# A change to a kernel

A Trainium2 kernel in raw Bass. Each change is traced through the code before it is run; then its result is given, and at the end why.

## The inputs

From the reference program:

~~~python
D_MODEL = 1024
BATCH = 1
SEQ = 128
DEPTH = 2
DEC_BATCH = 1
DEC_SEQ = 512
PAST_LEN = 128
GRID_W = 64
HEAD_DIM = 64
ROPE_BASE = 10000.0
Q_BLOCK = 128
NORM_EPS = 1e-6
NEG_INF = -1e30
DA_HEADS = 4
DA_QK = 32
DA_V = 2 * DA_QK
NA_HEADS = 4
NA_WIN_R = 8
NA_WIN_C = 16
NA_QCOLS = 16
NA_KCOLS = 2 * NA_WIN_C
SW_HEADS = 4
SW_KV_HEADS = 2
SW_WINDOW = 128
SW_BLOCK = SW_WINDOW
MLA_HEADS = 4
MLA_Q_RANK = 256
MLA_KV_RANK = 128
MLA_NOPE = 64
MLA_ROPE = 32
MLA_V = 64
N_BRANCH = 4
BRANCH_WIDTH = D_MODEL // 4
N_EXPERTS = 16
EC_CAPACITY = 2
D_EXPERT = 1024
IN_SIZES = (
    DA_HEADS * 2 * DA_QK, DA_HEADS * 2 * DA_QK, DA_HEADS * DA_V,
    NA_HEADS * HEAD_DIM, NA_HEADS * HEAD_DIM, NA_HEADS * HEAD_DIM,
    SW_HEADS * HEAD_DIM, SW_KV_HEADS * HEAD_DIM, SW_KV_HEADS * HEAD_DIM,
    MLA_Q_RANK, MLA_KV_RANK, MLA_ROPE,
)
IN_DIM = sum(IN_SIZES)
kernel_name = "hybrid_diffusion_prefix_step"
~~~

The reference program's inputs, by name, type and shape:

~~~text
x_prompt: float32 [1, 128, 1024]
x_sample: float32 [1, 512, 1024]
cache_diff_k: float32 [1, 2, 128, 4, 64]
cache_diff_v: float32 [1, 2, 128, 4, 64]
cache_na_k: float32 [1, 2, 128, 4, 64]
cache_na_v: float32 [1, 2, 128, 4, 64]
cache_swa_k: float32 [1, 2, 128, 2, 64]
cache_swa_v: float32 [1, 2, 128, 2, 64]
cache_mla_ckv: float32 [1, 2, 128, 128]
cache_mla_kpe: float32 [1, 2, 128, 32]
c: float32 [1, 1024]
c_ctx: float32 [1024]
w_mod: float32 [2, 1024, 6144]
b_mod: float32 [2, 6144]
g_norm1: float32 [2, 1024]
g_norm2: float32 [2, 1024]
w_in: float32 [2, 1024, 2464]
da_lambda: float32 [2, 4, 32]
da_subln: float32 [2, 64]
na_rpb: float32 [2, 4, 15, 31]
sw_sink: float32 [2, 4]
mla_q_norm: float32 [2, 256]
mla_w_uq: float32 [2, 256, 384]
mla_kv_norm: float32 [2, 128]
mla_w_ukv: float32 [2, 128, 512]
w_gate: float32 [2, 1024, 4096]
w_branch: float32 [2, 4, 256, 1024]
w_out: float32 [2, 1024, 1024]
w_router: float32 [2, 1024, 16]
w_e_gate: float32 [2, 16, 1024, 1024]
w_e_up: float32 [2, 16, 1024, 1024]
w_e_down: float32 [2, 16, 1024, 1024]
g_final: float32 [1024]
~~~

## The kernel

This version passes the check below. Parts that the changes do not touch are left out, as marked.

~~~python
import math
from contextlib import ExitStack
import numpy as np
import concourse.bass as bass
from concourse import mybir
F32 = mybir.dt.float32
F32R = mybir.dt.float32r
U32 = mybir.dt.uint32
ALU = mybir.AluOpType
ACT = mybir.ActivationFunctionType
AX = mybir.AxisListType
D, L, P = 1024, 2, 128
NS, NP = 512, 128
T = (NS + NP) // P
TS = NS // P
KD = D // P
GRID_W, HEADS, HD, DQK = 64, 4, 64, 32
NOPE, ROPE_D = 64, 32
DM_ = NOPE + ROPE_D
QR, KVR = 256, 128
NE, DE, CAP_S, CAP_P = 16, 1024, 64, 16
CAP = CAP_S + CAP_P
EPS = 1e-6
IN_DIM = 2464
NEG = -1e30
LAM_INIT = [0.8 - 0.6 * math.exp(-0.3 * l) for l in range(L)]
NW = 512
KC = 2
# ... lines 29 to 34 stand in the diff
CH_DENSE = 6 * NQ + (NQ + 1) * N_GATE + 2 * NQ
CH_EXP = 6 * NQ
CH_GATE0 = 2 * NQ
LOOPED = NE // 2 - 1
CH_LAYER = CH_DENSE + NE * CH_EXP
N_CHUNKS = CH_MOD + L * CH_LAYER
W_IN = {"D": (2048, 416), "Aq": (0, 256), "Akv": (256, 512), "Bq": (768, 256), "Bkv": (1024, 512), "C": (1536, 512)}
GATES = [("D", 0), ("D", 1), ("A", 0), ("A", 1), ("B", 0), ("B", 1), ("C", 0), ("C", 1)]
BR_NO = {"A": 0, "B": 1, "C": 2, "D": 3}
STREAM = [("W", "D"), ("W", "Aq"), ("W", "Akv"), ("W", "Bq"), ("W", "Bkv"), ("G", 0), ("B", 0), ("G", 1), ("B", 1), ("W", "C"),
          ("G", 2), ("B", 2), ("G", 3), ("B", 3), ("G", 4), ("B", 4), ("G", 5), ("B", 5), ("G", 6), ("B", 6), ("G", 7), ("B", 7)]
CHUNKS_IN = {pc: 1 if pc[0] == "B" else NQ for pc in STREAM}
CHUNK0 = {pc: sum(CHUNKS_IN[x] for x in STREAM[:i]) for i, pc in enumerate(STREAM)}
CH_OUT = CH_DENSE - 2 * NQ
NEXT_W = W_IN["D"][1]
BLOCKS = [("D", 0), ("D", 1), ("D", 2), ("D", 3), ("A", 0), ("A", 1), ("B", 0), ("B", 1), ("C", 0), ("C", 1)]
# ... lines 51 to 73 left out
UNITS, N_PASS = plan_units()
N_UNIT = len(UNITS)
UNIT_OF = {p: i for i, u in enumerate(UNITS) for p in u["passes"]}
FIRST_UNIT = {bi: min(i for i, u in enumerate(UNITS) if u["bi"] == bi) for bi in range(len(BLOCKS))}
# ... lines 78 to 99 left out
def plan_steps():
    at = [[[], [], []] for _ in range(N_UNIT + 2)]
    def spread(items, s0, s1):
        weight = [W_IN[pc[1]][1] if pc[0] == "W" else NW for _, pc, _, _ in items]
        n, total, done = 3 * (s1 - s0 + 1), sum(weight), 0
        for it, w in zip(items, weight):
            slot = done * n // total
            at[s0 + slot // 3][slot % 3].append(it)
            done += w
    first = {br: FIRST_UNIT[BLOCKS.index((br, 0))] for br in "ABC"}
# ... lines 110 to 128 left out
def plan_uses():
    order = [x for name in ("D", "Aq", "Akv") for x in parts(("W", name))] + [("prep", 0, g) for g in range(4)]
    order += [x for step in AT for slot in step for x in slot] + TAIL
    use, freed, full, at, before, last, open_at = {}, {}, {}, {}, {}, [None, None], None
# ... lines 133 to 157 left out
    for i, x in enumerate(seq):
        if x[2] == T - 1:
# ... lines 160 to 162 left out
            else:
                rest.append(c)
    return use, at, before, freed, full, n, lows, rest
# ... lines 166 to 168 left out
def chunk_no(l, c):
    return CH_MOD + l * CH_LAYER + c
def width_of(g):
    c = (g - CH_MOD) % CH_LAYER
    if CH_MOD <= g < N_CHUNKS:
        for pc in STREAM:
            if pc[0] == "W" and CHUNK0[pc] <= c < CHUNK0[pc] + NQ:
                return W_IN[pc[1]][1]
    return NW
# ... lines 178 to 186 stand in the diff
                w_branch, w_out, w_router, w_e_gate, w_e_up, w_e_down, g_final,
                k_ident, k_rope, k_mask_na, k_mask_sw,
                y_prompt, y_sample, new_diff_k, new_diff_v, new_na_k, new_na_v, new_swa_k, new_swa_v,
                new_mla_ckv, new_mla_kpe):
    ctx = ExitStack()
    with ctx:
        def sb(name, shape, dt=F32):
            return ctx.enter_context(nc.sbuf_tensor(name, shape, dt))
        def sem(name):
            return ctx.enter_context(nc.semaphore(name))
        x_dram = nc.dram_tensor("x_resid", (T * P, D), F32, kind="Internal").ap()
        xn_dram = nc.dram_tensor("x_normed", (T * P, D), F32, kind="Internal").ap()
        mod_dram = nc.dram_tensor("mod_rows", (L, 2, 6 * D), F32, kind="Internal").ap()
        rpb_dram = nc.dram_tensor("rpb_padded", (L, HEADS * 15, 127), F32, kind="Internal").ap()
# ... lines 201 to 212 stand in the diff
        oT_at = nc.sbuf_base
        oTr = sb("oTr", [P, 2560])
        sig_at = nc.sbuf_base
        sigr = sb("sigr", [P, 2560])
# ... lines 217 to 281 left out
        st = sb("st", [P, 160])
# ... lines 283 to 288 left out
        lg = sb("lg", [P, T, NE])
        lgs = sb("lgs", [P, 2, T])
        gateT = sb("gateT", [CAP, NE])
        idxT = sb("idxT", [CAP, NE], U32)
        gate_c = sb("gate_c", [CAP, 2])
        idx_s = sb("idx_s", [CAP, 2, 2], U32)
        idx_g = sb("idx_g", [CAP, 2, 2], U32)
        ps = [ctx.enter_context(nc.psum_tensor(f"bank{i}", [P, 1024], F32)) for i in range(4)]
# ... lines 297 to 303 stand in the diff
        bm_full = [sem(f"bm_full{i}") for i in range(2)]
        cs_ready, bm_zero, pair_ready = sem("cs_ready"), sem("bm_zero"), sem("pair_ready")
        mod_row, mod_tr, mod_col = sem("mod_row"), sem("mod_tr"), sem("mod_col")
        mod_sum, mod_out = sem("mod_sum"), sem("mod_out")
# ... lines 308 to 312 left out
        norm_tr, norm_high, norm_low = sem("norm_tr"), sem("norm_high"), sem("norm_low")
# ... lines 314 to 319 left out
        xn_out, y_done = ([sem(f"{n}{i}") for i in range(2)] for n in ("xn_out", "y_done"))
# ... lines 321 to 327 left out
        o_full, o_ev = sem("o_full"), sem("o_ev")
# ... lines 329 to 336 left out
        lg_full, lg_sub, lg_exp, aff_ready = sem("lg_full"), sem("lg_sub"), sem("lg_exp"), sem("aff_ready")
# ... lines 338 to 358 left out
        def xn_store(l, m):
            return 16 * ((3 if m % 2 == 0 else 2) * l + m // 2 + 1)
        def w_chunk(w, n0, width, kq):
            return w.rearrange("(k p) n -> p k n", p=P)[:, kq * KC:(kq + 1) * KC, n0:n0 + width]
        def three(out, lhs, rhs_high, rhs_low, start, stop):
            nc.tensor.matmul(out, lhs[0], rhs_high, start=start, stop=False)
            nc.tensor.matmul(out, lhs[0], rhs_low, start=False, stop=False)
            return nc.tensor.matmul(out, lhs[1], rhs_high, start=False, stop=stop)
        def bank_use(r, a=0, b=NW):
            return bank(5 + 2 * USE_BANK[r], a, b)
        def wait_full(eng, l, r):
            kind, n = FULL[r]
            if kind == "ring":
                eng.wait_ge(ring_used, chunk_no(l, n))
# ... lines 373 to 388 left out
        def gain_col(l, w, k, m):
            a = ((l * 2 + w) * KD + k) * 2 + (1 if m < TS else 0)
            return amod[:, a:a + 1]
        def shift_col(l, w, k, m):
            a = ((l * 6 + 3 * w) * KD + k) * 2 + (1 if m < TS else 0)
# ... lines 394 to 396 left out
        def _(sp):
            sp.dma_start(ident[:, :], k_ident).then_inc(const_in, 16)
            with nc.allow_non_contiguous_dma("columns of small vectors"):
                sp.dma_start(cT[:, 0, :], c_ctx.rearrange("(k p) -> p k", p=P)).then_inc(const_in, 16)
                sp.dma_start(cT[:, 1, :], c[0].rearrange("(k p) -> p k", p=P)).then_inc(const_in, 16)
                for w, g in ((0, g_norm1), (1, g_norm2)):
                    for l in range(L):
                        sp.dma_start(gn_col[:, 2 * l + w, :], g[l].rearrange("(k p) -> p k", p=P)).then_inc(const_in, 16)
# ... lines 405 to 414 stand in the diff
                if g >= RING:
                    sp.wait_ge(ring_used, g - RING + 1)
                sp.dma_start(ring[:, g % RING, :, :].rearrange("p h n -> p (h n)"),
                             w_mod[l, k * P:(k + 1) * P, s * D:(s + 1) * D]).then_inc(ring_full[g % RING], 16)
            for l in range(L):
                if l:
                    sp.wait_ge(lg_full, l)
                    sp.wait_ge(on_ready, T * l)
# ... lines 423 to 433 left out
                for dst, src in small:
                    sp.dma_start(dst, src).then_inc(small_in, 16)
                for dst, src in [
# ... lines 437 to 445 left out
                ]:
                    sp.dma_start(dst, src).then_inc(small_in, 16)
                n = 0
                def dense(w, n0, width=NW, chunks=NQ):
# ... lines 450 to 456 stand in the diff
                        dense(w_in[l], *W_IN[i])
                    elif kind == "G":
                        dense(w_gate[l], BR_NO[GATES[i][0]] * D + GATES[i][1] * NW)
                    else:
                        dense(w_branch[l, BR_NO[GATES[i][0]]], GATES[i][1] * NW, chunks=1)
# ... lines 462 to 489 stand in the diff
            def split_done(g, i=None):
                s, n = (low_pool, LOW_POOL[g]) if by_pool(g) else (low_dve, LOW_DVE[g])
                if i is None:
                    pe.wait_ge(s, n)
                else:
                    pe.wait_ge(s, i * (2 * CH_EXP // 4 * (1 if by_pool(g) else 3)) + n)
            def turn4(dst, src, done):
                for k in range(4):
                    ins = tr(dst(k), src(k), ident[:, :])
# ... lines 499 to 502 left out
            def mod_rows(q):
                for k in range(KD):
                    g = KD * q + k
                    pe.wait_ge(low_dve, g + 1)
# ... lines 507 to 515 left out
                    ins.then_inc(ring_used, 1)
# ... lines 517 to 538 left out
            for l in range(L):
# ... lines 540 to 559 left out
                def dense(pc, m, kq):
                    kind, r, g = pc[0], USE["dense", pc, m], chunk_no(l, CHUNK0[pc] + kq)
                    w = width_of(g)
                    if kq == 0:
# ... lines 564 to 566 left out
                    if m == 0:
                        split_done(g)
                    left = oT if kind == "B" else hT
                    n = CHUNKS_IN[pc] * KC
# ... lines 571 to 577 stand in the diff
                        ins.then_inc(tile_full, 1)
                def dense_tile(pc, m):
                    for kq in range(NQ):
                        dense(pc, m, kq)
# ... lines 582 to 664 left out
                def turn(ui):
# ... lines 666 to 670 left out
                    if ui:
                        pe.wait_ge(t_act, N_UNIT * l + ui)
                        pe.wait_ge(t_dve, TAIL_BEFORE[N_UNIT] * l + TAIL_BEFORE[ui])
                    if ui >= 2:
                        pe.wait_ge(o_ev, N_UNIT * l + ui - 1)
# ... lines 676 to 679 left out
                def values(ui):
                    un = UNITS[ui]
                    pe.wait_ge(t_act, N_UNIT * l + ui + 1)
                    pe.wait_ge(t_dve, TAIL_BEFORE[N_UNIT] * l + TAIL_BEFORE[min(ui + 2, N_UNIT)])
                    if ui:
                        pe.wait_ge(o_ev, N_UNIT * l + ui)
# ... lines 686 to 689 left out
                def turn_o(br, i):
                    r, ms = USE["oT", br, i], OT_M[i]
                    bank_free(r)
                    pe.wait_ge(o_ev, N_UNIT * l + LAST_OF[br] + 1)
                    if br == "A":
                        pe.wait_ge(on_ready, T * l + ms[-1] + 1)
                    for k in range(2):
                        for j, m in enumerate(ms):
                            at = (k * len(ms) + j) * P
# ... lines 699 to 728 left out
                def w_out_tile(half, m):
# ... lines 730 to 734 left out
                    elif r >= 4:
                        pe.wait_ge(wo_half, T * l + r - 3)
                    for kq in range(NQ):
                        g = chunk_no(l, CH_OUT + NQ * half + kq)
                        if m == 0:
                            split_done(g)
# ... lines 741 to 747 stand in the diff
                        ins.then_inc(wo_full, 1)
                for m in range(T):
                    w_out_tile(0, m)
                for m in range(T):
# ... lines 752 to 755 left out
                for m in range(T):
# ... lines 757 to 759 left out
                    for k in range(KD):
                        ins = three(bank(6, NE * m, NE * (m + 1)), [t[:, k, m * P:(m + 1) * P] for t in hT],
                                    w_r2[0][:, k, :], w_r2[1][:, k, :], k == 0, k == KD - 1)
                ins.then_inc(lg_full, 1)
# ... lines 764 to 769 left out
                tr(bank(3, NE, 2 * NE)[0:CAP, :], top_f[:, :], ident[0:NE, 0:NE]).then_inc(topT_tr, 1)
                def rows_turn(b, fills):
                    pe.wait_ge(xe_in[b], fills)
                    for half in range(2):
                        for k in range(4):
                            kk = 4 * half + k
                            ins = tr(bank(6 + half, k * CAP, (k + 1) * CAP), xe[0:CAP, b, kk * P:(kk + 1) * P], ident[0:CAP, 0:CAP])
# ... lines 777 to 779 left out
                g0 = chunk_no(l, CH_DENSE)
                def matrix(g, i, first, stat, before=()):
                    for k in range(KD):
                        for at, step in before:
                            if at == k:
# ... lines 785 to 792 stand in the diff
                    n_exp = i * 2 + (NE * l + e)
                    def turn_next():
                        rows_turn(1 - e, i * 16 + 16 * (NE // 2 * l + (1 if e == 0 else 2)))
                    def turn_hid():
                        for half in range(2):
                            pe.wait_ge(hid_ready, n_exp * 2 + (half + 1 + BUF))
                            for k in range(4):
                                kk = 4 * half + k
                                ins = tr(bank(6 + half, k * CAP, (k + 1) * CAP), hid[0:CAP, kk * P:(kk + 1) * P], ident[0:CAP, 0:CAP])
# ... lines 802 to 806 left out
                    rows_of = lambda b: lambda kk: [t[:, b, kk, :] for t in xeT]
                    matrix(g, i, 2, rows_of(e), [] if last else [(2, turn_next)])
                    if not last:
                        pe.wait_ge(xe_ready, n_exp * 2 + 4)
                        matrix(g + 2 * NQ, i, 0, rows_of(1 - e), [(0, silu_read(1)), (NQ, turn_hid)])
# ... lines 812 to 814 left out
                    matrix(g + (2 if last else 4) * NQ, i, 4, lambda kk: [t[:, kk, :] for t in hidT], [(0, hid_in(0)), (4, hid_in(1))])
                pe.wait_ge(xe_ready, 2 * NE * l + 2)
                matrix(g0, 0, 0, lambda kk: [t[:, 0, kk, :] for t in xeT])
                with pe.Fori(0, LOOPED) as i:
                    expert(0, i)
                    expert(1, i)
                expert(0, LOOPED)
                expert(1, LOOPED, last=True)
# ... lines 823 to 838 stand in the diff
            for g in range(2):
                A(csf[:, :, g], cT[:, g, :], ACT.Silu).then_inc(cs_ready, 1)
            act.wait_ge(cs_ready, 2)
            A(csT[:, :, 0:2], csf[:, :, :], ACT.Copy).then_inc(cs_ready, 1)
# ... lines 843 to 847 left out
            for g in range(HIGH):
                split_high(g)
# ... lines 850 to 862 left out
            for l in range(L):
# ... lines 864 to 868 left out
                def modulate(q, m, banks):
                    t = T * q + m
                    for half in range(2):
                        act.wait_ge(norm_tr, 2 * t + half + 1)
                        b = banks + 2 * (m % 2) + half
                        for k in range(4):
                            kk = 4 * half + k
# ... lines 876 to 880 left out
                def tile_out(pc, m):
# ... lines 882 to 884 left out
                    if kind == "W":
# ... lines 886 to 888 left out
                        A({"D": uD, "Aq": qA, "Akv": kvA, "Bq": qB, "Bkv": kvB, "C": uC}[name][:, m, :], bank_use(r, 0, w),
                          ACT.Copy).then_inc(tile_act, 1)
# ... lines 891 to 905 left out
                def ct_out(m):
                    act.wait_ge(ct_tr, 6 * l + m + 1)
                    b = m % 4
                    at = (m + 1) * P if m < T else 0
# ... lines 910 to 933 left out
                for z in range(3):
                    act.wait_ge(vm_full, 3 * l + z + 1)
                    A(vmla[:, 2 * z:2 * z + 2, :], bank(z).rearrange("p (k n) -> p k n", k=2), ACT.Copy).then_inc(vm_ev, 1)
# ... lines 937 to 954 left out
                def turn_o_high(br, i):
                    r, ms = USE["oT", br, i], OT_M[i]
                    wait_full(act, l, r)
                    A(oT[0][:, :, ms[0] * P:(ms[-1] + 1) * P], bank_use(r, 0, 2 * len(ms) * P).rearrange("p (k n) -> p k n", k=2),
                      ACT.Copy).then_inc(ot_high, 1)
# ... lines 960 to 972 left out
                for ui in range(N_UNIT + 2):
                    if ui < N_UNIT:
                        un = UNITS[ui]
                        w = len(un["kb"]) * P
                        for p in un["passes"]:
                            act.wait_ge(s_max, N_PASS * l + p + 1)
                            if p >= 4:
                                act.wait_ge(t_full, N_UNIT * l + UNIT_OF[p - 4] + 1)
# ... lines 981 to 987 left out
                    if 1 <= ui <= N_UNIT:
                        v = ui - 1
                        w = min(len(UNITS[v]["kb"]), 4) * P
                        act.wait_ge(t_full, N_UNIT * l + v + 1)
                        if v >= 2:
                            act.wait_ge(o_full, N_UNIT * l + v - 1)
                        A(probT[:, v % 2, 0:w], bank(4, 0, w), ACT.Copy).then_inc(t_act, 1)
# ... lines 995 to 1003 left out
                A(w_r2[0][:, :, :], w_r, ACT.Copy).then_inc(wr_high, 1)
# ... lines 1005 to 1015 left out
                g0 = chunk_no(l, CH_DENSE)
# ... lines 1017 to 1020 left out
                def silu(half, n, used):
                    act.wait_ge(ring_used, used)
                    act.wait_ge(hid_ready, n * 2 + BUF)
                    A(sil[0:CAP, half, :], bank(half)[0:CAP, :], ACT.Silu).then_inc(silu_ready, 1)
                def expert(e, i, last=False):
                    n_exp = i * 2 + (NE * l + e)
                    for j in range((4 if last else 6) * NQ):
                        g = g0 + CH_GATE0 + e * CH_EXP + j
                        if j == 4 and not last:
                            rows_high(1 - e, n_exp * 2 + 2)
                        if j == 4 * NQ and not last:
                            for half in range(2):
                                silu(half, n_exp + 1, i * (2 * CH_EXP) + g)
                        if j == (2 * NQ if last else 3 * NQ + 1):
# ... lines 1035 to 1044 stand in the diff
                    expert(0, i)
                    expert(1, i)
                expert(0, LOOPED)
                expert(1, LOOPED, last=True)
# ... lines 1049 to 1052 left out
        def _(dve):
# ... lines 1054 to 1057 left out
                ins.then_inc(dve_step, 1)
                dve.wait_ge(dve_step, steps[0])
            def split_low(g):
                if by_pool(g):
# ... lines 1062 to 1068 stand in the diff
            def backwards(ap):
                dims = [list(d) for d in ap.ap]
                step, n = dims[-1]
                return bass.AP(ap.tensor, ap.offset + step * (n - 1), dims[:-1] + [[-step, n]])
# ... lines 1073 to 1088 left out
            V.tensor_tensor(csT[:, :, 2:4], csf[:, :, :], csT[:, :, 0:2].bitcast(F32), ALU.subtract).then_inc(cs_ready, 1)
            def mod_evac(q):
                dve.wait_ge(ring_used, KD * (q + 1))
# ... lines 1092 to 1130 left out
            def stats(q, m, last=False):
# ... lines 1132 to 1137 left out
                if m >= 2 and not last:
                    dve.wait_ge(norm_tr, 2 * (t - 1))
                    if q % 2:
                        dve.wait_ge(xn_out[m % 2], xn_store(q // 2, m) - 16)
# ... lines 1142 to 1154 left out
            for l in range(L):
# ... lines 1156 to 1193 left out
                for m in range(T):
# ... lines 1195 to 1197 left out
                    src = bank(4 + 2 * (m % 2), 0, HEADS * DM_)
                    dst = uD[:, m, 0:HEADS * DM_]
                    if m == T - 1:
                        V.tensor_copy(dst, src).then_inc(qm_ready, 1)
# ... lines 1202 to 1219 left out
                def gate_mul(j, m):
                    r = USE["dense", ("B", j), m]
                    dve.wait_ge(tile_act, N_USE["act"] * l + count_of("dense", ("G", j), m))
# ... lines 1223 to 1226 left out
                def turn_o_low(br, i):
# ... lines 1228 to 1230 left out
                    V.tensor_tensor(oT[1][:, :, cols], bank_use(r, 0, 2 * len(ms) * P).rearrange("p (k n) -> p k n", k=2),
                                    oT[0][:, :, cols].bitcast(F32), ALU.subtract).then_inc(tile_dve, 1)
                def subln(i):
                    if i == 0:
                        dve.wait_ge(o_ev, N_UNIT * l + LAST_OF["A"] + 1)
# ... lines 1236 to 1250 left out
                def between(work):
                    for what, *x in work:
                        if what == "dense":
                            pc, m, kq = x
# ... lines 1255 to 1262 left out
                for ui in range(N_UNIT + 2):
# ... lines 1264 to 1293 left out
                    if 1 <= ui <= N_UNIT:
                        v = ui - 1
                        if len(UNITS[v]["kb"]) > 4:
                            dve.wait_ge(t_full, N_UNIT * l + v + 1)
                            if v >= 2:
                                dve.wait_ge(o_full, N_UNIT * l + v - 1)
                            V.tensor_copy(probT[:, v % 2, 4 * P:5 * P], bank(6, 0, P)).then_inc(t_dve, 1)
                    between(AT[ui][1])
                    if ui >= 2:
# ... lines 1303 to 1310 left out
                        dve.wait_ge(o_full, N_UNIT * l + v + 1)
                        V.tensor_scalar(O_SRC[un["br"]][:, un["m"], HD * un["head"]:HD * (un["head"] + 1)], bank(6, P, P + HD),
                                        rinv[:, r:r + 1], None, ALU.mult).then_inc(o_ev, 1)
# ... lines 1314 to 1317 left out
                for m in range(T):
                    for half in range(2):
                        ks = slice(4 * half, 4 * half + 4)
                        dve.wait_ge(mt_high, 2 * (T * l + m) + half + 1)
                        V.scalar_tensor_tensor(out=mergedT[1][:, ks, m * P:(m + 1) * P],
                                               in0=bank(2 * (m % 2) + half).rearrange("p (k n) -> p k n", k=4), scalar=0.5,
                                               in1=mergedT[0][:, ks, m * P:(m + 1) * P].bitcast(F32),
                                               op0=ALU.mult, op1=ALU.subtract).then_inc(mt_low, 1)
                dve.wait_ge(wr_high, l + 1)
                V.tensor_tensor(w_r2[1][:, :, :], w_r, w_r2[0][:, :, :].bitcast(F32), ALU.subtract).then_inc(wr_ready, 1)
                def residual(half, m, g):
# ... lines 1329 to 1331 left out
                    else:
                        dve.wait_ge(ring_used, g + 1)
# ... lines 1334 to 1355 left out
                dve.wait_ge(lg_full, l + 1)
# ... lines 1357 to 1359 left out
                V.tensor_tensor(lg[:, :, :], z, col(0), ALU.subtract).then_inc(lg_sub, 1)
# ... lines 1361 to 1367 left out
                for a, n, r0, rounds in ((0, NS, 0, CAP_S // 8), (NS, NP, CAP_S, CAP_P // 8)):
                    for r in range(rounds):
                        v8 = slice(r0 + 8 * r, r0 + 8 * r + 8)
                        src = affT[:, a:a + n]
# ... lines 1372 to 1376 left out
                V.tensor_scalar(top_f[:, CAP_S:CAP], top_i[:, CAP_S:CAP], float(NS), None, ALU.add).then_inc(top_ready, 1)
                dve.wait_ge(topT_tr, l + 1)
                then(V.tensor_copy(gateT[:, 0:NE], bank(3, 0, NE)[0:CAP, :]))
                V.tensor_copy(idxT[:, 0:NE], bank(3, NE, 2 * NE)[0:CAP, :]).then_inc(topT_ready, 1)
# ... lines 1381 to 1383 left out
                def exp_then(ins, count):
                    ins.then_inc(exp_step, 1)
                    dve.wait_ge(exp_step, count)
# ... lines 1387 to 1406 left out
                def y_half(half, e, used):
                    dve.wait_ge(ring_used, used)
# ... lines 1409 to 1411 left out
                g0 = chunk_no(l, CH_DENSE)
                def expert(e, i, last=False, gather=True):
                    n_exp = i * 2 + (NE * l + e)
                    down = (2 if last else 4) * NQ
                    for j in range(down + 2 * NQ):
# ... lines 1417 to 1421 left out
                        if j == 2 * NQ:
                            dve.wait_ge(ring_used, i * (2 * CH_EXP) + g)
                            for half in range(2):
                                dve.wait_ge(silu_ready, n_exp * 2 + (half + 1))
                                V.tensor_tensor(hid[0:CAP, half * NW:(half + 1) * NW], sil[0:CAP, half, :], bank(2 + half)[0:CAP, :], ALU.mult).then_inc(hid_ready, 1)
                        if j == 6 and gather:
                            V.tensor_copy(idx_g[:, e, 0:1], idxT[:, bass.ds(i * 2 + (e + 2), 1)]).then_inc(idx_ready, 1)
                        if j == 2 * NQ + 1:
                            dve.wait_ge(added, n_exp + (BUF - 1))
                            V.tensor_copy(gate_c[:, e:e + 1], gateT[:, bass.ds(i * 2 + e, 1)])
                            V.tensor_copy(idx_s[:, e, 0:1], idxT[:, bass.ds(i * 2 + e, 1)]).then_inc(gate_set, 1)
                        if j == (2 * NQ if last else 3 * NQ + 2):
                            for half in range(2):
# ... lines 1435 to 1452 stand in the diff
                expert(0, LOOPED, gather=False)
                expert(1, LOOPED, last=True, gather=False)
            dve.wait_ge(gfin_in, 16)
            for m in range(T):
                dve.wait_ge(x_in[m], 16 * (2 * L + 1))
                stats(2 * L, m, last=True)
        @block.gpsimd
        def _(pool):
            G = nc.gpsimd
# ... lines 1462 to 1478 left out
            for l in range(L):
# ... lines 1480 to 1489 left out
                def kv_store(br, pairs):
                    for dst, src in pairs:
                        pool.dma_start(dst, src).then_inc(kv_out[br], 16)
# ... lines 1493 to 1508 left out
                pool.wait_ge(norm_tr, 2 * T * (q1 + 1))
                def na_load(b, h):
                    for r in range(2):
                        off = ((l * HEADS + 2 * b + h) * 15 + 1 - r) * 127
                        src = bass.AP(rpb_dram.tensor, off, [[1, GRID_W], [127, 14], [1, GRID_W]])
                        pool.dma_start(na_tab[64 * r:64 * r + 64, h, :].rearrange("p (j n) -> p j n", n=GRID_W), src).then_inc(natab_in[h], 16)
# ... lines 1515 to 1520 left out
                def na_reload(h):
                    last = UNITS[FIRST_UNIT[BLOCKS.index(("B", 0))] + T * (h + 1) - 1]["passes"][-1]
                    pool.wait_ge(s_max, N_PASS * l + last + 1)
# ... lines 1524 to 1538 left out
                for j in range(2, N_GATE):
# ... lines 1540 to 1547 left out
                    for m in range(T):
# ... lines 1549 to 1552 left out
                        G.tensor_tensor(dst, dst, sig[:, m, :], ALU.add).then_inc(g_add, 1)
# ... lines 1554 to 1558 left out
                pool.dma_start(gate2_b[CAP_S:CAP, :], mod_dram[l, 0:1, 5 * D:6 * D].broadcast_to([CAP_P, D])).then_inc(gate2_in, 16)
                for m in range(T):
# ... lines 1561 to 1563 left out
                    pool.dma_start(xn_dram[m * P:(m + 1) * P, :], xn[:, m % 2, :]).then_inc(xn_out[m % 2], 16)
                pool.wait_ge(x_out, 16 * T * (l + 1))
                for b in range(2):
                    pool.wait_ge(xn_out[b], xn_store(l, 4 - b))
                def gather(b, ready):
                    pool.wait_ge(idx_ready, ready)
# ... lines 1570 to 1586 stand in the diff
                    pool.sem_inc(pool_held, 1)
                    pool.indirect_dma_start(out=x_dram, out_offset=bass.IndirectOffsetOnAxis(ap=idx_s[:, e, 0:1], axis=0),
                                            in_=ybuf[0:CAP, e, :], in_offset=None, compute_op=ALU.add).then_inc(y_out, 16)
                    if not last:
                        for j in range(HIGH, 2 * HIGH + 1, HIGH):
                            split_low(g0 + at + CH_EXP + j, i)
                    pool.wait_ge(y_out, n_exp * 16 + 16)
                    pool.sem_inc(added, 1)
                split_low(g0)
# ... lines 1596 to 1598 left out
                for j in range(HIGH, CH_GATE0 + 2 * HIGH + 1, HIGH):
                    split_low(g0 + j)
# ... lines 1601 to 1643 left out
    return np.eye(P, dtype=np.float32), rope, np.ascontiguousarray(np.concatenate([na, na], axis=0)[:, ::-1]), sw
def kernel(**inputs):
# ... lines 1646 to 1651 left out
    for name, a in given:
        arrays[f"in_{name}"] = a
        args.append(nc.dram_tensor(f"in_{name}", a.shape, mybir.dt.from_np(a.dtype), kind="ExternalInput").ap())
    for i, shape in enumerate(_OUTS):
        args.append(nc.dram_tensor(f"out_{i}", shape, F32, kind="ExternalOutput").ap())
# ... lines 1657 to 1659 left out
~~~

## The check

Each version is built for the chip and then run in the instruction-level simulator with its race detector on. The run must end, and the outputs must be finite and agree with the reference within bounds. A version can fail by a data race, a semaphore race, a deadlock, NaN or inf, wrong values, a read of memory that it has not written, or a refusal by the build. The simulator fills memory that was never written with NaN and refuses most reads of bytes that still belong to an earlier tile.

## Change 1, to the kernel above

~~~diff
--- before.py
+++ after.py
@@ -29,6 +29,9 @@
 NQ = KD // KC
 RING = 8
 HIGH = 4
+RING_E = 16
+HIGH_E = 8
+SLOT_E = [8, 9, 10, 11, 12, 0, 1, 2, 3, 4, 5, 6, 7, 13, 14, 15]
 N_MOD = 6 * D // NW
 CH_MOD = NQ * N_MOD * L
 N_GATE = 8
@@ -178,9 +181,25 @@
 def by_pool(g):
     l, c = divmod(g - CH_MOD, CH_LAYER)
     return g >= CH_MOD and g % 4 == 3 and (c >= CH_DENSE or (c < HIGH and l > 0))
+def plan_ring():
+    slot, fills, free, hslot, hfree = [], [], [], [], []
+    count, last, hlast = [0] * RING_E, [None] * RING_E, [None] * HIGH_E
+    for g in range(N_CHUNKS):
+        e = (g - CH_MOD) % CH_LAYER - CH_DENSE if g >= CH_MOD else -1
+        a, h = (SLOT_E[e % RING_E], e % HIGH_E) if e >= 0 else (g % RING, g % HIGH)
+        count[a] += 1
+        slot.append(a)
+        fills.append(count[a])
+        free.append(None if last[a] is None else last[a] + 1)
+        hslot.append(h)
+        hfree.append(None if hlast[h] is None else hlast[h] + 1)
+        last[a] = hlast[h] = g
+    return slot, fills, free, hslot, hfree
+SLOT, FILLS, SLOT_FREE, HSLOT, HIGH_FREE = plan_ring()
+LOOP_FILLS = 2 * CH_EXP // RING_E
 MOD_COLS = [sum(1 for r in range(q) if r % 3 < 2) for q in range(6 * L + 1)]
-LOW_POOL = [sum(map(by_pool, range(g + 1))) for g in range(N_CHUNKS + HIGH)]
-LOW_DVE = [g + 1 - LOW_POOL[g] for g in range(N_CHUNKS + HIGH)]
+LOW_POOL = [sum(map(by_pool, range(g + 1))) for g in range(N_CHUNKS)]
+LOW_DVE = [g + 1 - LOW_POOL[g] for g in range(N_CHUNKS)]
 def hybrid_step(nc, x_prompt, x_sample, cache_diff_k, cache_diff_v, cache_na_k, cache_na_v, cache_swa_k,
                 cache_swa_v, cache_mla_ckv, cache_mla_kpe, c, c_ctx, w_mod, b_mod, g_norm1, g_norm2, w_in,
                 da_lambda, da_subln, na_rpb, sw_sink, mla_q_norm, mla_w_uq, mla_kv_norm, mla_w_ukv, w_gate,
@@ -201,12 +220,15 @@
         def over(name, shape, base, first):
             return nc.alloc_sbuf_tensor_at(name, shape, F32R, offset=(base + 31) // 32 * 32 + 4 * first)
         ring_at = nc.sbuf_base
-        ring = sb("ring", [P, RING, KC, NW])
-        low = over("low", [P, RING, KC, NW], ring_at, 0)
-        high = sb("high", [P, HIGH, KC, NW], F32R)
-        hT = [sb("hT_high", [P, KD, T * P], F32R), sb("hT_low", [P, KD, T * P], F32R)]
+        sb("ring_mem", [P, RING * KC * NW])
         att_at = nc.sbuf_base
         att = sb("att", [P, 9952])
+        ring = nc.alloc_sbuf_tensor_at("ring", [P, RING_E, KC, NW], F32, offset=(ring_at + 31) // 32 * 32)
+        low = over("low", [P, RING_E, KC, NW], ring_at, 0)
+        high_at = nc.sbuf_base
+        sb("high_mem", [P, HIGH * KC * NW])
+        high = over("high", [P, HIGH_E, KC, NW], high_at, 0)
+        hT = [sb("hT_high", [P, KD, T * P], F32R), sb("hT_low", [P, KD, T * P], F32R)]
         U_at = nc.sbuf_base
         U = sb("U", [P, 7680])
         M = sb("M", [P, 5120])
@@ -297,7 +319,7 @@
         def bank(i, a=0, b=NW):
             return ps[i // 2][:, NW * (i % 2) + a:NW * (i % 2) + b]
         const_in = sem("const_in")
-        ring_full = [sem(f"ring_full{i}") for i in range(RING)]
+        ring_full = [sem(f"ring_full{i}") for i in range(RING_E)]
         ring_used = sem("ring_used")
         high_done, low_dve, low_pool = sem("high_done"), sem("low_dve"), sem("low_pool")
         small_in = sem("small_in")
@@ -405,10 +427,10 @@
             sp.dma_start(rope[:, :, :], k_rope.rearrange("(m p) n -> p m n", p=P)).then_inc(const_in, 16)
             sp.dma_start(mask_na[:, :], k_mask_na).then_inc(const_in, 16)
             sp.dma_start(mask_sw[:, :, :], k_mask_sw).then_inc(const_in, 16)
-            def fill(slot, src, used, width=NW):
-                if used is not None:
-                    sp.wait_ge(ring_used, used)
-                sp.dma_start(ring[:, slot, :, 0:width], src).then_inc(ring_full[slot], 16)
+            def fill(g, src, width=NW):
+                if SLOT_FREE[g] is not None:
+                    sp.wait_ge(ring_used, SLOT_FREE[g])
+                sp.dma_start(ring[:, SLOT[g], :, 0:width], src).then_inc(ring_full[SLOT[g]], 16)
             for g in range(CH_MOD):
                 q, k = divmod(g, KD)
                 l, s = divmod(q, 6)
@@ -450,7 +472,7 @@
                     nonlocal n
                     for kq in range(chunks):
                         g = chunk_no(l, n)
-                        fill(g % RING, w_chunk(w, n0, width, kq), g - RING + 1, width)
+                        fill(g, w_chunk(w, n0, width, kq), width)
                         n += 1
                 for kind, i in STREAM:
                     if kind == "W":
@@ -462,28 +484,35 @@
                 for j in range(2):
                     dense(w_out[l], j * NW)
                 g0 = chunk_no(l, CH_DENSE)
-                def matrix(w, n, g, i):
+                def matrix(w, n, g, i=None):
                     for k in range(KD):
-                        slot = (g + k) % RING
                         src = w[l].rearrange("e (k p) n -> p e k n", p=P)[:, bass.ds(n, 1), k:k + 1, :]
-                        sp.wait_ge(ring_used, i * (2 * CH_EXP) + (g + k - RING + 1))
-                        sp.dma_start(ring[:, slot, :, :].rearrange("p h n -> p (h n)"),
-                                     src.rearrange("p e k n -> p (e k n)")).then_inc(ring_full[slot], 16)
+                        if i is not None:
+                            sp.wait_ge(ring_used, i * (2 * CH_EXP) + SLOT_FREE[g + k])
+                        elif SLOT_FREE[g + k] is not None:
+                            sp.wait_ge(ring_used, SLOT_FREE[g + k])
+                        if i is None and g == g0 and k == 0:
+                            sp.wait_ge(o_ev, N_UNIT * (l + 1))
+                        if i is None and SLOT[g + k] == 13:
+                            sp.wait_ge(norm_tr, 2 * T * (2 * l + 2))
+                            for b in range(2):
+                                sp.wait_ge(xn_out[b], xn_store(l, 4 - b))
+                        sp.dma_start(ring[:, SLOT[g + k], :, :].rearrange("p h n -> p (h n)"),
+                                     src.rearrange("p e k n -> p (e k n)")).then_inc(ring_full[SLOT[g + k]], 16)
                 def expert(e, i, last=False):
-                    g = g0 + CH_GATE0 + e * CH_EXP
-                    matrix(w_e_up, i * 2 + e, g, i)
+                    g = g0 + 2 * CH_GATE0 + e * CH_EXP
                     if not last:
-                        matrix(w_e_gate, i * 2 + (e + 1), g + 2 * NQ, i)
-                    matrix(w_e_down, i * 2 + e, g + (2 if last else 4) * NQ, i)
-                matrix(w_e_gate, 0, g0, 0)
+                        matrix(w_e_gate, i * 2 + (e + 1), g, i)
+                    matrix(w_e_down, i * 2 + e, g + (0 if last else 2 * NQ), i)
+                    if not last:
+                        matrix(w_e_up, i * 2 + (e + 1), g + 4 * NQ, i)
+                matrix(w_e_gate, 0, g0)
+                matrix(w_e_up, 0, g0 + CH_GATE0)
                 with sp.Fori(0, LOOPED) as i:
                     expert(0, i)
                     expert(1, i)
                 expert(0, LOOPED)
                 expert(1, LOOPED, last=True)
-            for j in range(HIGH):
-                g = N_CHUNKS + j
-                fill(g % RING, w_chunk(w_e_down[L - 1, NE - 1], 0, NW, j), g - RING + 1)
         @block.tensor
         def _(pe):
             mm, tr = nc.tensor.matmul, nc.tensor.transpose
@@ -571,7 +600,7 @@
                     for k in range(KC):
                         kk = kq * KC + k
                         ins = three(bank_use(r, 0, w), [t[:, kk, m * P:(m + 1) * P] for t in left],
-                                    high[:, g % HIGH, k, 0:w], low[:, g % RING, k, 0:w], kk == 0, kk == n - 1)
+                                    high[:, HSLOT[g], k, 0:w], low[:, SLOT[g], k, 0:w], kk == 0, kk == n - 1)
                     if m == T - 1:
                         ins.then_inc(ring_used, 1)
                     elif kk == n - 1:
@@ -741,7 +770,7 @@
                         for k in range(KC):
                             kk = kq * KC + k
                             ins = three(bank(4 + r % 4), [t[:, kk, m * P:(m + 1) * P] for t in mergedT],
-                                        high[:, g % HIGH, k, :], low[:, g % RING, k, :], kk == 0, kk == KD - 1)
+                                        high[:, HSLOT[g], k, :], low[:, SLOT[g], k, :], kk == 0, kk == KD - 1)
                         if m == T - 1:
                             ins.then_inc(ring_used, 1)
                     if m < T - 1:
@@ -785,8 +814,8 @@
                                 step()
                         split_done(g + k, i)
                         for half in range(2):
-                            ins = three(bank(first + half)[0:CAP, :], stat(k), high[:, (g + k) % HIGH, half, :],
-                                        low[:, (g + k) % RING, half, :], k == 0, k == KD - 1)
+                            ins = three(bank(first + half)[0:CAP, :], stat(k), high[:, HSLOT[g + k], half, :],
+                                        low[:, SLOT[g + k], half, :], k == 0, k == KD - 1)
                         ins.then_inc(ring_used, 1)
                 def expert(e, i, last=False):
                     g = g0 + CH_GATE0 + e * CH_EXP
@@ -823,16 +852,16 @@
         @block.scalar
         def _(act):
             A = nc.scalar.activation
-            def split_high(g, i=None, w=None):
+            def split_high(g, i=None):
                 if i is None:
-                    act.wait_ge(ring_full[g % RING], 16 * (g // RING + 1))
-                    if g >= HIGH:
-                        act.wait_ge(ring_used, g - HIGH + 1)
+                    act.wait_ge(ring_full[SLOT[g]], 16 * FILLS[g])
+                    if HIGH_FREE[g] is not None:
+                        act.wait_ge(ring_used, HIGH_FREE[g])
                 else:
-                    act.wait_ge(ring_full[g % RING], i * (16 * 2 * CH_EXP // RING) + 16 * (g // RING + 1))
-                    act.wait_ge(ring_used, i * (2 * CH_EXP) + (g - HIGH + 1))
-                w = w or width_of(g)
-                A(high[:, g % HIGH, :, 0:w], ring[:, g % RING, :, 0:w], ACT.Copy).then_inc(high_done, 1)
+                    act.wait_ge(ring_full[SLOT[g]], i * (16 * LOOP_FILLS) + 16 * FILLS[g])
+                    act.wait_ge(ring_used, i * (2 * CH_EXP) + HIGH_FREE[g])
+                w = width_of(g)
+                A(high[:, HSLOT[g], :, 0:w], ring[:, SLOT[g], :, 0:w], ACT.Copy).then_inc(high_done, 1)
             def high_part(dst, src, done):
                 return A(dst, src.rearrange("p (k n) -> p k n", k=4), ACT.Copy).then_inc(done, 1)
             act.wait_ge(const_in, 16 * N_CONST)
@@ -1035,10 +1064,16 @@
                             for half in range(2):
                                 act.wait_ge(hid_tr, n_exp * 2 + (half + 1))
                                 high_part(hidT[0][:, 4 * half:4 * half + 4, :], bank(6 + half, 0, 4 * CAP), hidT_high)
-                        split_high(g + HIGH, i, NEXT_W if last and l + 1 < L and j >= 4 * NQ - HIGH else NW)
+                        if not last or j < CH_GATE0:
+                            split_high(g + HIGH_E, i)
+                        elif l + 1 < L and j < CH_GATE0 + HIGH:
+                            split_high(chunk_no(l + 1, j - CH_GATE0))
+                act.wait_ge(lg_full, l + 1)
+                for j in range(HIGH, HIGH_E):
+                    split_high(g0 + j)
                 rows_high(0, 2 * NE * l)
                 for j in range(CH_GATE0):
-                    split_high(g0 + j + HIGH)
+                    split_high(g0 + j + HIGH_E)
                 for half in range(2):
                     silu(half, NE * l, g0 + CH_GATE0)
                 with act.Fori(0, LOOPED) as i:
@@ -1062,7 +1097,7 @@
                     return
                 dve.wait_ge(high_done, g + 1)
                 w = width_of(g)
-                V.tensor_tensor(low[:, g % RING, :, 0:w], ring[:, g % RING, :, 0:w], high[:, g % HIGH, :, 0:w].bitcast(F32),
+                V.tensor_tensor(low[:, SLOT[g], :, 0:w], ring[:, SLOT[g], :, 0:w], high[:, HSLOT[g], :, 0:w].bitcast(F32),
                                 ALU.subtract).then_inc(low_dve, 1)
             def low_part(dst, src, top, done):
                 V.tensor_tensor(dst, src.rearrange("p (k n) -> p k n", k=4), top.bitcast(F32), ALU.subtract).then_inc(done, 1)
@@ -1435,18 +1470,23 @@
                                 ks = slice(4 * half, 4 * half + 4)
                                 dve.wait_ge(hidT_high, n_exp * 2 + (half + 1))
                                 low_part(hidT[1][:, ks, :], bank(6 + half, 0, 4 * CAP), hidT[0][:, ks, :], hidT_low)
-                        if not by_pool(g + HIGH):
-                            dve.wait_ge(high_done, i * (2 * CH_EXP) + (g + HIGH + 1))
-                            w = NEXT_W if last and l + 1 < L and j >= 4 * NQ - HIGH else NW
-                            V.tensor_tensor(low[:, (g + HIGH) % RING, :, 0:w], ring[:, (g + HIGH) % RING, :, 0:w],
-                                            high[:, g % HIGH, :, 0:w].bitcast(F32), ALU.subtract).then_inc(low_dve, 1)
+                        ahead = g + HIGH_E
+                        if last and j >= CH_GATE0:
+                            if l + 1 < L and j < CH_GATE0 + HIGH:
+                                split_low(chunk_no(l + 1, j - CH_GATE0))
+                        elif not by_pool(ahead):
+                            dve.wait_ge(high_done, i * (2 * CH_EXP) + (ahead + 1))
+                            V.tensor_tensor(low[:, SLOT[ahead], :, :], ring[:, SLOT[ahead], :, :],
+                                            high[:, HSLOT[ahead], :, :].bitcast(F32), ALU.subtract).then_inc(low_dve, 1)
                     dve.wait_ge(gate_set, n_exp + 1)
                     y_half(0, e, i * (2 * CH_EXP) + (g + 1))
                     y_half(1, e, i * (2 * CH_EXP) + (g + 1)).then_inc(y_ready, 1)
+                for j in range(HIGH, HIGH_E):
+                    split_low(g0 + j)
                 rows_mod(0, 2 * NE * l, 2 * NE * l)
                 rows_low(0, 2 * NE * l)
                 for j in range(CH_GATE0):
-                    split_low(g0 + j + HIGH)
+                    split_low(g0 + j + HIGH_E)
                 with dve.Fori(0, LOOPED) as i:
                     expert(0, i)
                     expert(1, i)
@@ -1570,17 +1610,22 @@
                     pool.sem_inc(pool_held, 1)
                     pool.indirect_dma_start(out=xe[0:CAP, b, :], out_offset=None, in_=xn_dram,
                                             in_offset=bass.IndirectOffsetOnAxis(ap=idx_g[:, b, 0:1], axis=0)).then_inc(xe_in[b], 16)
-                def split_low(g, i=None, w=NW):
+                def split_low(g, i=None):
                     n = g + 1 if i is None else i * (2 * CH_EXP) + (g + 1)
+                    w = width_of(g)
                     pool.wait_ge(high_done, n)
-                    G.tensor_tensor(low[:, g % RING, :, 0:w], ring[:, g % RING, :, 0:w], high[:, g % HIGH, :, 0:w].bitcast(F32),
+                    G.tensor_tensor(low[:, SLOT[g], :, 0:w], ring[:, SLOT[g], :, 0:w], high[:, HSLOT[g], :, 0:w].bitcast(F32),
                                     ALU.subtract).then_inc(low_pool, 1)
                 g0 = chunk_no(l, CH_DENSE) + HIGH - 1
                 def expert(e, i, last=False, rows=True):
                     n_exp = i * 2 + (NE * l + e)
                     at = CH_GATE0 + e * CH_EXP
                     for j in range(2 * HIGH + HIGH, (4 if last else 6) * NQ + 1, HIGH):
-                        split_low(g0 + at + j, i, NEXT_W if last and l + 1 < L and j == 4 * NQ else NW)
+                        if last and j == 4 * NQ:
+                            if l + 1 < L:
+                                split_low(chunk_no(l + 1, HIGH - 1))
+                        else:
+                            split_low(g0 + at + j, i)
                         if j == 4 * HIGH and rows:
                             gather(e, i * 2 + (NE * l + e + 3))
                     pool.wait_ge(y_ready, n_exp + 2)
~~~

### Trace

1. Hunks in order.
- Constants: RING_E=16, HIGH_E=8, SLOT_E.
- `plan_ring`: SLOT, FILLS, SLOT_FREE, HSLOT, HIGH_FREE; LOOP_FILLS; LOW_POOL and LOW_DVE shortened to N_CHUNKS.
- SBUF: `ring`/`low` get 16 slots over `ring_mem`+`att`; `high` gets 8 slots over `high_mem`+`hT_high`.
- 16 `ring_full` semaphores.
- SP: `fill`, expert matrices reordered, new waits on o_ev, norm_tr, xn_out; tail fills removed.
- PE: indices through HSLOT/SLOT in three places.
- ACT: `split_high`, last expert, new lg_full wait, prologue splits of e=4..7.
- DVE: the same lookahead of 8. Pool: `split_low` with `width_of`.

2. Constants. NQ=4, CH_EXP=24, CH_GATE0=8, CH_DENSE=24+40+8=72. `w_chunk` with KC=2 gives 4 chunks per 512 columns; CH_MOD=NQ·N_MOD·L=4·12·2=96. CH_LAYER=72+384=456, N_CHUNKS=1008. For l=0, g0=168; for l=1, the layer starts at 552 and g0=624. Let e=g−g0. LOOP_FILLS=48/16=3. One iteration has 48 chunks, a multiple of 16 and 8, so slots repeat exactly.

3. Memory extents. A slot is KC·NW=1024 floats. `ring_mem` has 8192 floats and `att` 9952, together 18144; the ring needs 16384, so it ends at att float 8192. Slots 8..12 are att 0..5119, slots 13..15 are att 5120..8191. `high_mem` has 4096 floats; `high` takes 8192, so slots 4..7 cover the first 4096 of the 5120 floats of `hT_high`. `hT_low` is untouched. Total SBUF does not grow, because the old `high` had the same 4096 floats. Eight more semaphores are added; the full total cannot be formed.

4. Does the SP order match PE's? SP: gate0 at e=0..7, up0 at 8..15, then `g = g0 + 2 * CH_GATE0 + e * CH_EXP`: next gate 16..23, down 24..31, next up 32..39. PE: up at g0+8, gate at `g + 2 * NQ`=16, down at 24; second expert up at 32, gate 40, down 48. They match. In the loop's second expert, next up sits at 56..63, which PE reads as iteration 1, e=8+48=56. The last: expert(1,7) fills down at 40+336=376..383; PE reads down at `g + 2 * NQ` = 32+8+336=376. The weight index is 15 there. All 384 chunks are covered.

5. Ring waits. Loop chunk e=16 takes SLOT_E[0]=8, SLOT_FREE=g0+0+1. At i=3 the wait is 144+g0+1, meaning e=144 has been used; the chunk is e=160 and its predecessor in the slot is 144. For e=63, predecessor 47. Fills: e=16 at l=0 is fill 2 of slot 8; at i=1 the wait is 48+32, fill 5, and indeed e=0,16,32,48,64 are five fills. For l=0 the first slot 0 chunk is e=5, preceded by g=160, wait 161, which PE reaches in the dense part. For l=1, dense g=552 uses slot 0, last held by e=373 (373%16=5), so 542. These close.

6. What frees att before slots 8..12 are filled? `if i is None and g == g0 and k == 0` waits `o_ev, N_UNIT * (l + 1)`, which is every attention output evacuated. SP also issued g=167 earlier, having waited for `ring_used` 160: all stream chunks through c=63 consumed, hence gates, branches and their transposes too. Whether a `kv_store` from an att tile could still be outstanding here, and which tiles lie in att, is in lines left out.

7. Slots 13..15: e=13 has SLOT 13, in the first up matrix with i None. SP waits `norm_tr, 2 * T * (2 * l + 2)`, the second norm of the layer, and `xn_out[b]` at `xn_store(l, 4 - b)`. For b=0, m=4: 16(3l+3). For b=1, m=3: 16(2l+2). Pool uses the same `xn_out` counts before the gather; together with the `norm_tr` count, the xn tiles' transposes and stores have completed. Can the wait deadlock? SP formerly needed `ring_used` g0+6 before e=13, which itself needs PE in the experts, later than norm2. No new cycle comes from here.

8. The `high` overlap with hT. e=4..7 have HSLOT 4..7; for l=0 HIGH_FREE is None. `act.wait_ge(lg_full, l + 1)` precedes them, and lg_full is incremented by the router matmul, the last reader of hT, issued after every gate matmul of the layer. DVE's own reads of `hT[0]` produced the low half that the router needed, so they are ordered. Conversely, layer 1's write of hT follows norm_tr, which needs x with all `y_out` adds, which needs the last down matrix through `y_half`. That orders PE's reads of high 4..7 at e=380..383. Low slots in att are protected from the next norm's xn in the same way.

9. Lookahead deadlock. ACT at step j splits e=8+24·x+j+8 and waits HIGH_FREE, which is chunk (that−8) used, so PE position g+j+1. Formerly `g + HIGH` with 4 slots gave g+4−4+1: the same position. The `silu` and `hid_tr` steps keep their j, so no event waits later than it did. The prologue splits e=4..7 need only slots 12,0,1,2 filled, none of which needs expert progress; e=8..15 then need PE at e=0..7, after `rows_high`. This closes.

10. DVE and Pool coverage. Since g0%4=0, Pool has e%4=3. Prologue: e=3, then 7,11,15,19 from j=4..16. Expert 0: at=8, base 3: j=12..24 gives 23,27,31,35, then after y_ready 39,43. Expert 1: at=32 gives 47,51,55,59, then 63,67. Expert (0,7) ends with 375,379; last has j=12→383 and j=16→`chunk_no(l + 1, HIGH - 1)`. No gap. DVE takes e=4..6 in its new loop (7 returns by `by_pool`), then 8..15, then lookahead 16 on. `high_done` is waited as i·48+ahead+1, and ACT splits strictly in chunk order.

11. Last expert. ACT j=0..7 splits 376..383; j=8..11 splits c=0..3 of layer 1. At j=8, `hidT` is written before the split, so PE can use e=376, which HIGH_FREE[552] asks (hlast[0] is e=376). DVE has the same order. Widths: `width_of(552)` is 416, what the SP fill moves. For l=1 nothing is split past 1007, no tail fill exists, and the shortened LOW arrays are indexed only below N_CHUNKS; `ahead` reaches at most g0+63.

12. Does SP run into layer 1 too soon? After the last fills it waits `lg_full, l` and `on_ready, T * l`, both met early, and issues the small and cache loads of lines left out. If a destination lay in att 0..8191, it would collide with live slots. att has 1760 floats above 8191, and the destinations cannot be seen; nothing printed shows a collision.

13. Operands. `high` and `low` stay F32R, `ring` F32; ACT, DVE and Pool touch SBUF only, as the Trainium skill's PSUM page requires of Pool. The DMA-engine page warns that intermediate counts of a shared semaphore prove nothing; here a slot's next fill is issued only after PE used the previous one, whose full 16 was waited for, so one fill per semaphore is in flight.

14. Weighing. Slot, fill, high and low counts all agree at first, middle and last trips. The riskiest new access is ACT writing high 4..7 over hT, closed by `act.wait_ge(lg_full, l + 1)`; next are the fills over att, closed by the o_ev, norm_tr and xn_out waits as far as the lines show. The residual risk is a tile of att with another life in the lines left out, which would be a data race. The forecast is a pass.

Verdict before the run: it passes the check (chance of passing: 75 in 100).

### Result

The version passed the check. It also gave the right result on a Trainium2 chip.

## Why change 1 passed

A near version failed with a data race:

~~~text
RaceCondition: Single-core race (core 0)
WRITE(ring_49) without proper synchronization with prior op READ(att) which is PE instruction #3793, but this WRITE is only synchronized with PE instructions through #3760. The current op is SDMA packets on HWDGE queue of SP (qSPDynamicHW) engines 0,1,2,3,4,5,6,7,8,9,10,11,12,13,14,15 (#208 on engine 0).
Prior Instruction I-6280 :  PE Matmult wait:S[norm_low]>=16 out=[dt.float32@bank0_set:[[1024, 128], [1, 128]]] in=[dt.float32@ident_set:[[128, 128], [1, 128]], dt.float32@att_set+5120:[[9952, 128], [1, 128]]] start_tensor_calc=True stop_tensor_calc=True is_transpose=True tile_size=(128, 128) tile_position=(0, 0) 
[cut]
~~~

From that version to this one:

~~~diff
--- before.py
+++ after.py
@@ -495,4 +495,5 @@
                             sp.wait_ge(o_ev, N_UNIT * (l + 1))
                         if i is None and SLOT[g + k] == 13:
+                            sp.wait_ge(norm_tr, 2 * T * (2 * l + 2))
                             for b in range(2):
                                 sp.wait_ge(xn_out[b], xn_store(l, 4 - b))
~~~

The place where it could most easily break is the fill of ring slots 13 to 15. `ring` now runs past `ring_mem` (8192 floats) into `att`, so slot 13 begins at att float 8·1024 − 8192 + 5·1024 = 5120. The near version's message names this address: a PE transpose reads `att_set+5120`, and an SP-queue DMA writes over it, synchronised with PE only through #3760 while the read is #3793.

The tile read there is likely one of `xn`, whose placement is left out. Each tile of a layer's second norm has two readers: Pool's DMA into `xn_dram`, counted by `xn_out`, and PE's transposes, counted by `norm_tr`. The near version waited only for the stores, and a finished store says nothing about PE's transposes of the same tile. `sp.wait_ge(norm_tr, 2 * T * (2 * l + 2))` adds the other reader: two counts per tile and T = 5 tiles, so 20 at l = 0 and 40 at l = 1, which is every norm transpose through the layer's second norm.

It stands at `SLOT[g + k] == 13`, before that DMA, and slots 14 and 15 follow it on the same queue. The deciding rule comes from the code and the message: memory with two readers is free only after both. Slots 8 to 12 are held, as far as the printed lines show, by the `o_ev` wait, and `high` slots 4 to 7 over `hT_high` by ACT's `lg_full` wait.

The trace in hindsight. The forecast was right. Step 7 decided it: it takes the `norm_tr` count and the `xn_out` counts together as covering "transposes and stores", which are the two readers that matter. Step 14 ranked ACT's write over `hT_high` first and the att fills second; the near run failed at an att fill. Step 7 assumed that `xn` lies under slots 13 to 15, which the printed lines do not give; the message's `att_set+5120` supports it. Steps 6 and 12 rested on left-out lines, for the tiles in `att` behind `kv_store` and for layer 1's early loads. The simulator pass settles both for its race detector. The separate chip run gave the right result."}

To carry over. When a prefetch buffer is laid over memory with an earlier life, list every reader of the old tile and check that the first overwriting DMA waits for each one: here the store's semaphore did not cover the TensorE transposes of the same tile.
